# A change to a kernel

A Trainium2 kernel in raw Bass. Each change is traced through the code before it is run; then its result is given, and at the end why.

## The inputs

From the reference program:

~~~python
D_MODEL = 1024
BATCH = 1
SEQ = 512
DEPTH = 2
HEAD_DIM = 64
SWA_Q_HEADS = 8
SWA_KV_HEADS = 2
SWA_GROUP = SWA_Q_HEADS // SWA_KV_HEADS
SWA_WINDOW = 128
MOBA_HEADS = 8
MOBA_BLOCK = 256
MOBA_TOPK = 3
MOBA_Q_CHUNK = 128
HGRN_HEADS = 8
HGRN_DK = D_MODEL // HGRN_HEADS
HGRN_DV = D_MODEL // HGRN_HEADS
HGRN_WIDTH = HGRN_HEADS * HGRN_DK
HGRN_CHUNK = 64
D_FF = 2816
N_EVEN = (DEPTH + 1) // 2
N_ODD = DEPTH // 2
DEEPNORM_ALPHA = (2 * DEPTH) ** 0.25
DEEPNORM_BETA = (8 * DEPTH) ** -0.25
FFN_RES_WEIGHT = 0.5
LN_EPS = 1e-5
RMS_EPS = 1e-6
ATTN_SCALE = HEAD_DIM ** -0.5
SWA_Q_W = SWA_Q_HEADS * HEAD_DIM
SWA_KV_W = SWA_KV_HEADS * HEAD_DIM
MOBA_W = MOBA_HEADS * HEAD_DIM
EVEN_SPLITS = (SWA_Q_W, SWA_Q_W + SWA_KV_W, SWA_Q_W + 2 * SWA_KV_W,
               SWA_Q_W + 2 * SWA_KV_W + MOBA_W, SWA_Q_W + 2 * SWA_KV_W + 2 * MOBA_W)
EVEN_IN_WIDTH = SWA_Q_W + 2 * SWA_KV_W + 3 * MOBA_W
EVEN_OUT_WIDTH = SWA_Q_W + MOBA_W
_drawn_inputs = setup_inputs
def setup_inputs(seed: int = 0) -> dict:
    key = jax.random.key(seed)
    ks = jax.random.split(key, 13)
    f32 = jnp.float32
    def nrm(k, shape, scale):
        return jax.random.normal(k, shape, f32) * scale
    return {
        "x": nrm(ks[0], (BATCH, SEQ, D_MODEL), 1.0),
        "ffn_w1": nrm(ks[1], (DEPTH, 2, D_MODEL, D_FF), D_MODEL ** -0.5),
        "ffn_w3": nrm(ks[2], (DEPTH, 2, D_MODEL, D_FF), D_MODEL ** -0.5),
        "ffn_w2": nrm(ks[3], (DEPTH, 2, D_FF, D_MODEL), D_FF ** -0.5 * DEEPNORM_BETA),
        "ln_g": 1.0 + nrm(ks[4], (DEPTH, 3, D_MODEL), 0.02),
        "ln_b": nrm(ks[5], (DEPTH, 3, D_MODEL), 0.02),
        "attn_w_in": nrm(ks[6], (N_EVEN, D_MODEL, EVEN_IN_WIDTH), D_MODEL ** -0.5),
        "attn_sinks": nrm(ks[7], (N_EVEN, SWA_Q_HEADS), 1.0),
        "attn_w_out": nrm(ks[8], (N_EVEN, EVEN_OUT_WIDTH, D_MODEL), EVEN_OUT_WIDTH ** -0.5 * DEEPNORM_BETA),
        "hgrn_w_in": nrm(ks[9], (N_ODD, D_MODEL, 4 * HGRN_WIDTH), D_MODEL ** -0.5),
        "hgrn_norm_g": 1.0 + nrm(ks[10], (N_ODD, HGRN_DV), 0.02),
        "hgrn_w_out": nrm(ks[11], (N_ODD, HGRN_WIDTH, D_MODEL), HGRN_WIDTH ** -0.5 * DEEPNORM_BETA),
        "hgrn_lower_bounds": nrm(ks[12], (DEPTH, HGRN_WIDTH), 0.1),
    }
def setup_inputs(seed=0):
    import zlib
    import numpy as np
    out = dict(_drawn_inputs(seed))
    spreads = {}
    factors = {'attn_sinks': 8.0, 'hgrn_norm_g': 23.349, 'hgrn_lower_bounds': 8.0}
    for name, (base, spread) in spreads.items():
        noise = np.random.default_rng([zlib.crc32(name.encode()), seed]).standard_normal(out[name].shape)
        drawn = base * np.exp(spread * noise) if base else spread * noise
        out[name] = __import__('jax').numpy.asarray(drawn.astype(out[name].dtype))
    for name, factor in factors.items():
        out[name] = (out[name] * factor).astype(out[name].dtype)
    return out
~~~

## The kernel

This version passes the check below. Parts that the changes do not touch are left out, as marked.

~~~python
import numpy as np
import concourse.bass as bass
from concourse import mybir
from contextlib import ExitStack
F32 = mybir.dt.float32
F32R = mybir.dt.float32r
ALU = mybir.AluOpType
ACT = mybir.ActivationFunctionType
AX = mybir.AxisListType
P = 128
D = 1024
T = 512
# ... lines 13 to 18 left out
RING = 3
HALF = D // 2
# ... lines 21 to 27 left out
HALF_CHUNK = 64
FREE_AT_START = 4
HD = 64
SCALE = HD ** -0.5
SLOPES = [2.0 ** (-8.0 * (i + 1) / 16) for i in range(16)]
WINDOW = 128
FAR = 1.0e30
# ... lines 35 to 39 left out
SIZES = {"ffn": (FFN_RING, 2, 3), "attn": (13, 4, 4), "hgrn": (20, 4, 4)}
PRODUCTS = ["P1", "P2", "P6", "P5", "P7", "P3", "P4"]
# ... lines 42 to 44 left out
RIGHT_USER = {RIGHT[name]: name for name in RIGHT}
RIGHT_HALF = {RIGHT[name]: i % 2 for i, name in enumerate(PRODUCTS)}
LEFT_SLOT = {name: i for i, name in enumerate(["A11", "A12", "S1", "S2", "S3", "S4", "A22"])}
# ... lines 48 to 69 left out
UNITS = [0, 4, 8, 14, 20]
FILLS = {u: (1, (0, 1, 1, 1, 2, 1, 2, 1, 2, 1, 2)[u] if u < 11 else int(u == 12)) for u in range(UNITS[4])}
# ... lines 72 to 74 left out
def mixer_blocks(kind):
    return 2 * sum(name != "down" for name, _ in mixer_slabs(kind))
# ... lines 77 to 81 left out
def mixer_schedule(kind):
    quarters = iter([("quarter", s, c) for s in range(2, len(mixer_slabs(kind)) - 1) for c in range(4)])
    def fill(n):
        return [next(quarters) for _ in range(n)]
    steps = []
    if kind == "attn":
        for u in range(3):
            steps += [("scores", u)] + ([("norm_probs", u - 1)] if u else []) + fill(1)
        for u in range(UNITS[4]):
            steps.append(("turn_probs", u))
            if u + 3 < UNITS[4]:
                steps.append(("scores", u + 3))
            if u + 2 < UNITS[4]:
# ... lines 95 to 98 left out
    for g in range(4):
        own = [("level", g, a) for a in range(0 if g == 0 else 2, 8)] + [("turn_keys", g), ("updates", g)]
        n = 4 * len(MIXER_SLABS[kind][1][g]) - 4
        for at, step in enumerate(own):
            steps += [step] + fill(n * (at + 1) // len(own) - n * at // len(own))
# ... lines 104 to 111 left out
def splits(plan, urgent, reach):
    out = {}
    for at, step in enumerate(plan):
        if step[0] == "quarter" and step[2] == 3:
            near = [i for i in range(at + 1, min(at + 1 + reach, len(plan))) if plan[i][0] in urgent]
            out.setdefault(near[0] if near else at, []).append(step[1] + RING)
# ... lines 118 to 120 left out
def attention_unit(u):
    if u < UNITS[2]:
        return u // 2, SWA_UNITS[u % 2], u % 2, u % 2 == 1
    v = u - UNITS[2]
    return 4 + v // 3, MOBA_UNITS[v % 3], v % 3, v % 3 == 2
def unit_blocks(u):
    return sum(len(keys) for _, keys in attention_unit(u)[1])
def decay_at(m):
    return 2 * T - 4 * T // m
def build_trunk(nc, x_in, w1, w3, w2, ln_g, ln_b, aw_in, sinks, aw_out, hw_in, hnorm, hw_out, lbs_in, out,
# ... lines 131 to 136 left out
    for n, ph in enumerate(phases):
# ... lines 138 to 142 left out
        else:
            for i in range(SIZES[ph[0]][0]):
                slot_of[s0 + i] = free[i % RING]
            n_ = SIZES[ph[0]][0] % RING
            free = free[n_:] + free[:n_]
    before = [[p[0] for p in phases[:n] if p[0] != "ffn"] for n in range(len(phases))]
    block_base = [sum(mixer_blocks(kind) for kind in kinds) for kinds in before]
    out_base = [8 * kinds.count("hgrn") for kinds in before]
    with ExitStack() as ctx:
        def sb(name, shape, dt=F32):
            return ctx.enter_context(nc.sbuf_tensor(name, shape, dt))
        def sem(name):
            return ctx.enter_context(nc.semaphore(name))
        raw = sb("raw", [P, RING, SLAB])
        w_hi = sb("w_hi", [P, RING, SLAB], F32R)
        w_lo = sb("w_lo", [P, RING, SLAB], F32R)
        x = sb("x", [P, NT, D])
        xt_hi = sb("xt_hi", [P, DC, T], F32R)
        xt_lo = sb("xt_lo", [P, DC, T], F32R)
        lng = sb("lng", [P, D])
        lnb = sb("lnb", [P, D])
        stats = sb("stats", [P, 2, 6])
        meanvar = sb("meanvar", [P, NT, 2])
        vareps = sb("vareps", [P, NT])
        rstd = sb("rstd", [P, NT])
        neghalf = sb("neghalf", [P, 8])
        ident = sb("ident", [P, P])
        gate = sb("gate", [P, 2, T])
        hid = sb("hid", [P, 2, T])
        h_hi = sb("h_hi", [P, 2, T], F32R)
        h_lo = sb("h_lo", [P, 2, T], F32R)
        psum = ctx.enter_context(nc.psum_tensor("psum", [P, 8 * T], F32))
        bank = [psum[:, i * T:(i + 1) * T] for i in range(8)]
        with ExitStack() as ffn_only:
            def over(name, shape, dt=F32):
                return ffn_only.enter_context(nc.sbuf_tensor(name, shape, dt))
# ... lines 179 to 186 left out
        arena = sb("arena", [P, ARENA])
        cursor = [0]
        def cut(*shape):
            n = int(np.prod(shape))
            part = arena[:, cursor[0]:cursor[0] + n]
            cursor[0] += n
            assert cursor[0] <= ARENA
            if len(shape) == 2:
                return part.rearrange("p (a b) -> p a b", b=shape[1])
            if len(shape) == 3:
                return part.rearrange("p (a b c) -> p a b c", b=shape[1], c=shape[2])
            return part
        q_t = cut(2, 2, T)
# ... lines 200 to 205 left out
        probs = [probs_two[:, 0, :], probs_two[:, 1, :], hid[:].rearrange("p j t -> p (j t)")]
# ... lines 207 to 220 left out
        block_decay = cut(2 * T)
        squares = block_decay[:, 0:2 * T].rearrange("p (a b) -> p a b", b=P)
        within = cut(2, T)
        within_halves = within.rearrange("p h t -> p (h t)").rearrange("p (x i t) -> p x i t", i=2, t=HALF_CHUNK)
        keys_tok = cut(2, T)
        normed = keys_tok.rearrange("p h n -> p (h n)").rearrange("p (t n) -> p t n", n=GW)
        state = cut(2, 3, P)
        sig_pos, sig_neg = gate, hid
        def last_h(part, j):
            return part[:, 2 * j:2 * j + 2, T // 2:T]
        neg_max = sb("neg_max", [P, 3, 4])
        sums = sb("sums", [P, 4, 4])
        sink_part = sb("sink_part", [P, 4, 4])
        inv_sum = sb("inv_sum", [P, 2, 2, 2])
# ... lines 235 to 240 stand in the diff
        lb_m = sb("lb_m", [P, 8])
        lb_e = sb("lb_e", [P, 2, 8])
        lb_r = sb("lb_r", [P, 8])
        lower = sb("lower", [P, 8])
        span = sb("span", [P, 8])
        pair_mask_f = hid[:, 0, 0:7 * 64].rearrange("p (a b) -> p a b", b=64)
        pair_mask = sb("pair_mask", [P, 7, 64], mybir.dt.uint8)
        mean_sq = sb("mean_sq", [P, 8])
        rms_in = sb("rms_in", [P, 8])
        rms = sb("rms", [P, 8])
        x_loaded = [sem(f"x_loaded{t}") for t in range(NT)]
        x_half_loaded = [sem(f"x_half_loaded{t}") for t in range(2)]
        raw_half_landed = sem("raw_half_landed")
# ... lines 254 to 259 stand in the diff
        lo_ready = sem("lo_ready")
        up1_done = sem("up1_done")
        up3_done = sem("up3_done")
        gate_done = sem("gate_done")
        hid_done = sem("hid_done")
        h_hi_done = sem("h_hi_done")
        h_lo_done = sem("h_lo_done")
        y_done = sem("y_done")
        first_down_of_two = sem("first_down_of_two")
        even_landed = sem("even_landed")
        odd_landed = sem("odd_landed")
        left_summed = sem("left_summed")
        right_summed = sem("right_summed")
        left_hi_ready = sem("left_hi_ready")
        left_lo_ready = sem("left_lo_ready")
# ... lines 275 to 283 left out
        rstd_ready = sem("rstd_ready")
        centred = sem("centred")
        scaled = sem("scaled")
        ln_done = sem("ln_done")
        turn_done = sem("turn_done")
        xt_hi_done = sem("xt_hi_done")
        xt_lo_done = sem("xt_lo_done")
        out_stored = sem("out_stored")
        small_loaded = sem("small_loaded")
        lb_turned = sem("lb_turned")
        lb_exp = sem("lb_exp")
        set_up = sem("set_up")
        masks_step = sem("masks_step")
        proj_done = sem("proj_done")
        proj_kept = sem("proj_kept")
# ... lines 299 to 307 stand in the diff
        probs_t_dve = sem("probs_t_dve")
        probs_normed = sem("probs_normed")
        pair_done = sem("pair_done")
        out_turned = sem("out_turned")
        keys_ready = sem("keys_ready")
        level_done = sem("level_done")
        level_scaled = sem("level_scaled")
        level_kept = sem("level_kept")
        level_merged = sem("level_merged")
        keys_turned = sem("keys_turned")
        keys_tok_ready = sem("keys_tok_ready")
        updates_done = sem("updates_done")
        states_ready = sem("states_ready")
        outputs_done = sem("outputs_done")
        squares_done = sem("squares_done")
# ... lines 323 to 339 left out
        for n, ph in enumerate(phases):
# ... lines 341 to 343 left out
            for i, name in enumerate(names):
# ... lines 345 to 364 left out
        def left_parts(name):
            k = LEFT_SLOT[name]
            if k < 2:
                return [part[:].rearrange("p j t -> p (j t)")[:, k * T:(k + 1) * T].rearrange("p (j t) -> p j t", j=2)
                        for part in (h_hi, h_lo)]
# ... lines 370 to 375 left out
        def right_parts(n, name):
            cols = slice(RIGHT_HALF[name] * SLAB // 2, (RIGHT_HALF[name] + 1) * SLAB // 2)
            return [part[:, spare_slot[n], cols].rearrange("p (c n) -> p c n", c=2) for part in (w_hi, w_lo)]
# ... lines 379 to 384 left out
        def right_free(f, p, name):
            at = PRODUCTS.index(RIGHT_USER[name])
            if at >= 2:
                return product_done, product_count(f, p, PRODUCTS[at - 2])
            if p:
                return product_done, product_count(f, p - 1, ("P4", "P3")[at])
# ... lines 391 to 396 left out
        def _(sp):
# ... lines 398 to 414 left out
            def load_params(n):
# ... lines 416 to 418 left out
                sp.dma_start(lng[:], ln_g[l, k:k + 1, :].broadcast_to([P, D])).then_inc(par_loaded[0], 16)
                sp.dma_start(lnb[:], ln_b[l, k:k + 1, :].broadcast_to([P, D])).then_inc(par_loaded[1], 16)
# ... lines 421 to 433 left out
            def load_small():
                sp.dma_start(sink_b[:], sinks[0:1, :].broadcast_to([P, 8])).then_inc(small_loaded, 16)
# ... lines 436 to 439 left out
            for n, (kind, wi, _, _) in enumerate(phases):
                s0 = bases[n][0]
                if kind == "ffn":
# ... lines 443 to 473 left out
                    for i, src in enumerate((down_slab(c, NG - 3), up_slab(b, NG - 1), down_slab(c, NG - 2),
                                             down_slab(c, NG - 1))):
                        load_slab(s0 + UPS + i, src)
                else:
                    for s, (name, g) in enumerate(mixer_slabs(kind)):
                        if s == RING:
                            load_params(n)
                        if kind == "attn":
                            swa, moba = 8 * HD, 8 * HD + 4 * HD
# ... lines 483 to 500 left out
        def _(pool):
# ... lines 502 to 509 left out
                steps[0] += 1
                pool.wait_ge(masks_step, steps[0])
            def distances(table, tile, keys, window):
                n = len(keys) * P
                then(pool.iota(table, pattern=[[-1, n]], base=(tile - keys[0]) * P, channel_multiplier=1,
                               allow_small_or_imprecise_dtypes=True))
                then(pool.affine_select(out=table, in_=table, compare_op=ALU.is_ge, fill=FAR,
                                        base=(tile - keys[0]) * P, pattern=[[-1, n]], channel_multiplier=1))
                if window:
                    then(pool.affine_select(out=table, in_=table, compare_op=ALU.is_ge, fill=FAR,
                                            base=WINDOW - 1 - (tile - keys[0]) * P, pattern=[[1, n]],
                                            channel_multiplier=-1))
            def attention_tables():
                for table, tiles in [(dist_swa, SWA_UNITS[0] + SWA_UNITS[1])] + list(zip(dist_moba, MOBA_UNITS)):
                    at = 0
                    for tile, keys in tiles:
                        distances(table[:, at:at + len(keys) * P], tile, keys, table is dist_swa)
                        at += len(keys) * P
            then(pool.memset(pair_mask_f, 1.0))
            for a, m in enumerate(LEVELS):
                view = pair_mask_f[:, a, :].rearrange("p (b e) -> p b e", e=m)
                then(pool.affine_select(out=view, in_=view, compare_op=ALU.is_ge, fill=0.0, base=0,
                                        pattern=[[-2 * m, 64 // m], [0, m]], channel_multiplier=1))
                then(pool.affine_select(out=view, in_=view, compare_op=ALU.is_ge, fill=0.0, base=m - 1,
                                        pattern=[[2 * m, 64 // m], [0, m]], channel_multiplier=-1))
            def low(s):
                pool.wait_ge(hi_ready, s + 1)
                for part in range(4):
                    cols = slice(part * SLAB // 4, (part + 1) * SLAB // 4)
                    op = pool.tensor_tensor(w_lo[:, slot_of[s], cols], raw[:, slot_of[s], cols],
                                            w_hi[:, slot_of[s], cols].bitcast(F32), ALU.subtract)
                op.then_inc(lo_ready, 1)
            def norm_powers(n, tiles):
                for t in tiles:
                    pool.wait_ge(var_ready, NT * n + t + 1)
                    pool.tensor_tensor(rstd[:, t:t + 1], vareps[:, t:t + 1], neghalf[:, 0:1],
                                       ALU.pow).then_inc(rstd_ready, 1)
            def shift(n, tiles):
                pool.wait_ge(par_loaded[1], 16 * (n + 1))
                for t in tiles:
                    pool.wait_ge(scaled, t + 1)
                    pool.tensor_tensor(x[:, t, :], x[:, t, :], lnb[:], ALU.add).then_inc(ln_done, 1)
            pool.wait_ge(lo_ready, 2)
            low(2)
            for n, (kind, _, _, _) in enumerate(phases):
                s0 = bases[n][0]
                if kind == "ffn":
                    for j in range(RING, FFN_RING):
                        low(s0 + j)
                    for j, tiles in enumerate(((0, 1), (2, 3), ())):
# ... lines 560 to 563 left out
                        norm_powers(n, tiles)
                        if n == last_phase and j == 0:
                            shift(n, tiles)
                else:
# ... lines 568 to 573 left out
                    for at, step in enumerate(plan):
# ... lines 575 to 577 left out
                        for s in split_at.get(at, ()):
                            if s <= len(slabs) and s0 + s < n_slabs:
                                low(s0 + s)
                    for j, tiles in ((0, (0, 1)), (1, (2, 3)), (2, ())):
# ... lines 582 to 584 left out
                        norm_powers(n, tiles)
        @block.scalar
        def _(act):
            def high(s):
# ... lines 589 to 591 left out
                act.activation(w_hi[:, slot_of[s], :], raw[:, slot_of[s], :], ACT.Copy).then_inc(hi_ready, 1)
            def turn_high(turn, t):
                for b in range(2):
                    act.wait_ge(turn_done, 8 * turn + 2 * t + b + 1)
                    act.activation(xt_hi[:, 4 * b:4 * b + 4, t * P:(t + 1) * P],
                                   bank[4 + 2 * (t % 2) + b].rearrange("p (c n) -> p c n", n=P),
                                   ACT.Copy).then_inc(xt_hi_done, 1)
# ... lines 599 to 604 left out
            def left_high(f, p, name):
# ... lines 606 to 611 left out
                act.activation(left_parts(name)[0], left_source(name), ACT.Copy).then_inc(left_hi_ready, 1)
            def right_high(n, f, p, name):
# ... lines 614 to 618 left out
                act.activation(right_parts(n, name)[0], right_source(n, name), ACT.Copy).then_inc(right_hi_ready, 1)
            def hid_high(src, G, used, count):
                for j in range(2):
                    act.wait_ge(hid_done, 2 * G + j + 1)
                    act.wait_ge(used, count)
                    act.activation(h_hi[:, j, :], src[:, j, :], ACT.Copy).then_inc(h_hi_done, 1)
# ... lines 625 to 630 left out
            def first_turn_high(b):
                for t in range(2):
                    act.wait_ge(turn_done, 2 * b + t + 1)
                    act.activation(xt_hi[:, 4 * b:4 * b + 4, t * P:(t + 1) * P],
                                   bank[4 + 2 * t + b].rearrange("p (c n) -> p c n", n=P),
                                   ACT.Copy).then_inc(xt_hi_done, 1)
            first_turn_high(0)
            act.wait_ge(raw_half_landed, 16)
            act.activation(w_hi[:, 0, 0:SLAB // 2], raw[:, 0, 0:SLAB // 2], ACT.Copy).then_inc(hi_half_ready, 1)
            first_turn_high(1)
            act.wait_ge(raw_landed[0], 16)
            act.activation(w_hi[:, 0, SLAB // 2:SLAB], raw[:, 0, SLAB // 2:SLAB], ACT.Copy).then_inc(hi_ready, 1)
            high(1)
            turn_high(0, 2)
            turn_high(0, 3)
            high(2)
            act.wait_ge(lb_turned, 1)
            act.activation(lb_t[:].rearrange("p l h -> p (l h)"), bank[4][:, 0:16], ACT.Copy).then_inc(lb_exp, 1)
            act.wait_ge(set_up, 2)
            act.activation(lb_e[:], lb_t[:], ACT.Exp).then_inc(lb_exp, 1)
            def keep_block(kind, slabs, s, j, block):
                name, g = slabs[s]
                src = bank[proj_bank(s, j)]
# ... lines 654 to 660 stand in the diff
                elif name == "kv":
                    op = act.activation(v_swa, src.rearrange("p (t n) -> p t n", n=P), ACT.Copy)
                elif name == "kb":
                    op = act.activation(k_moba[:, g % 2, j, :], src, ACT.Copy)
                elif name == "vb":
                    op = act.activation(v_moba[g % 2][:, 2 * j:2 * j + 2, :], two_tiles, ACT.Copy)
                elif name == "f":
                    if g:
                        act.wait_ge(keys_ready, 2 * (g - 1) + j + 1)
                    act.activation(sig_pos[:, j, :], src, ACT.Sigmoid)
                    op = act.activation(sig_neg[:, j, :], src, ACT.Sigmoid, scale=-1.0)
                elif name == "q":
                    op = act.activation(qp[:, g % 2, j, :], src, ACT.Silu)
                elif name == "g":
                    op = act.activation(out_gate[:, g % 2, 2 * j:2 * j + 2, :], two_tiles, ACT.Silu)
                else:
                    op = act.activation(values[:, g % 2, 2 * j:2 * j + 2, :], two_tiles, ACT.Copy)
                op.then_inc(proj_kept, 1)
                if name == "kv" and j == 0:
                    act.wait_ge(kv_halves, 1)
                    act.dma_start(k_swa[HD:P, 0, :], k_swa[0:HD, 0, :]).then_inc(kv_copied[0], 16)
                    act.wait_ge(proj_kept, block + 1)
# ... lines 683 to 696 stand in the diff
                        op = act.activation(sink_part[:, head % 4, tiles[0][0]:tiles[0][0] + 2],
                                            neg_max[:, u % 3, 2 * i:2 * i + 2], ACT.Exp, bias=sink_b[:, head:head + 1])
                op.then_inc(exp_done, 1)
            def probs_first_bank(u):
                act.wait_ge(probs_turned, u + 1)
                act.activation(probs_t[:, u % 2, 0:4 * P], bank[4], ACT.Copy).then_inc(probs_t_act, 1)
            def pair_out_high(pair, K0):
                g, j = divmod(pair, 2)
                act.wait_ge(pair_done, pair + 1)
                src, dst = bank[6 + j], (odd_hi if g % 2 else h_hi)[:, j, :]
                if g == 3:
                    src, dst = src.rearrange("p (c n) -> p c n", c=2), last_h(xt_hi, j)
                elif g == 2:
                    act.wait_ge(y_done, 8 * (K0 + 1))
                act.activation(dst, src, ACT.Copy).then_inc(h_hi_done, 1)
            def turned_out_high(outs, K, last):
                if not outs:
                    act.wait_ge(small_loaded, 48)
                for j in range(2):
# ... lines 716 to 721 left out
                    act.activation(dst, src, ACT.Copy, scale=norm_col[:]).then_inc(h_hi_done, 1)
            for n, (kind, _, _, _) in enumerate(phases):
                s0, K0, H0 = bases[n]
                if kind == "ffn":
# ... lines 726 to 765 left out
                    for j in range(2):
                        act.wait_ge(hid_done, 2 * (G0 + NG))
                        act.activation(last_h(xt_hi, j), hid[:, j, :].rearrange("p (c n) -> p c n", c=2),
                                       ACT.Copy).then_inc(h_hi_done, 1)
# ... lines 770 to 772 left out
                else:
# ... lines 774 to 781 left out
                    for at, step in enumerate(plan):
# ... lines 783 to 793 left out
                        elif step[0] == "turn_keys":
                            for h in range(2):
                                act.wait_ge(keys_turned, 2 * step[1] + h + 1)
                                act.activation(keys_tok[:, h, :], bank[4 + h], ACT.Copy).then_inc(keys_tok_ready, 1)
# ... lines 798 to 805 left out
                        for s in split_at.get(at, ()):
# ... lines 807 to 810 left out
            for t in range(2):
                act.wait_ge(centred, NT * last_phase + t + 1)
                act.wait_ge(rstd_ready, NT * last_phase + t + 1)
                act.activation(x[:, t, :], x[:, t, :], ACT.Copy, scale=rstd[:, t:t + 1]).then_inc(scaled, 1)
        @block.vector
        def _(dve):
            def turn_low(turn, t):
                for b in range(2):
                    dve.wait_ge(xt_hi_done, 8 * turn + 2 * t + b + 1)
                    part = (slice(None), slice(4 * b, 4 * b + 4), slice(t * P, (t + 1) * P))
                    dve.tensor_tensor(xt_lo[part], bank[4 + 2 * (t % 2) + b].rearrange("p (c n) -> p c n", n=P),
                                      xt_hi[part].bitcast(F32), ALU.subtract).then_inc(xt_lo_done, 1)
            def hiddens(G):
                dst = (hid, hid_odd)[G % NG % 2]
                for j in range(2):
                    dve.wait_ge(gate_done, 2 * G + j + 1)
                    dve.wait_ge(up3_done, 2 * G + j + 1)
                    dve.tensor_tensor(dst[:, j, :], bank[2 + j][:], gate[:, j, :], ALU.mult).then_inc(hid_done, 1)
# ... lines 829 to 833 left out
            def left_sum(f, p, name):
                a, b, op, sum_of = {"S1": ("A21", "A22", ALU.add, None), "S3": ("A11", "A21", ALU.subtract, None),
# ... lines 836 to 844 left out
            def right_sum(n, f, p, name):
                a, b, op, sum_of = {"T3": ("B22", "B12", ALU.subtract, None), "T2": ("T3", "B11", ALU.add, "T3"),
# ... lines 847 to 859 left out
            def add_product(f, p, name, b0, targets, weight):
                for t in range(2):
                    dve.wait_ge(product_done, product_count(f, p, name, t))
                    for i, (row, half) in enumerate(targets):
# ... lines 864 to 866 left out
                        dve.scalar_tensor_tensor(out=x_piece(row, t, half), in0=bank[b0 + t][:], scalar=weight / ALPHA,
                                                 in1=x_piece(row, t, half), op0=ALU.mult,
                                                 op1=ALU.add).then_inc(product_added, 1)
            def keep_product(f, p, name, b0, kept, weight):
                for t in range(2):
                    dve.wait_ge(product_done, product_count(f, p, name, t))
                    if p == 0:
                        op = dve.tensor_scalar(kept[:, t, :], bank[b0 + t][:], weight / ALPHA, None, ALU.mult)
                    else:
                        dve.wait_ge(product_added, added_count(f, p - 1, name, t + 1))
                        op = dve.scalar_tensor_tensor(out=kept[:, t, :], in0=bank[b0 + t][:], scalar=weight / ALPHA,
                                                      in1=kept[:, t, :], op0=ALU.mult, op1=ALU.add)
                    op.then_inc(product_added, 1)
            combined = [0]
            def combine_kept(f):
                def add(dst, src):
                    dve.tensor_tensor(dst, dst, src, ALU.add).then_inc(kept_combined, 1)
                    combined[0] += 1
                dve.wait_ge(product_added, added_count(f, NP - 1, "P6", 2))
                for t in range(2):
                    add(kept6[:, t, :], kept1[:, t, :])
                for t in range(2):
                    add(x_piece(0, t, 0), kept1[:, t, :])
                dve.wait_ge(kept_combined, combined[0])
                for row, half in ((0, 1), (1, 0), (1, 1)):
                    for t in range(2):
                        dve.wait_ge(product_added, added_at[row, t, half])
                        add(x_piece(row, t, half), kept6[:, t, :])
                dve.wait_ge(kept_combined, combined[0])
            def add_piece(K, k, weight, banks, ends_mixer=False):
                t, half = divmod(k, 2)
                dve.wait_ge(y_done, 8 * K + k + 1 - 2 * (ends_mixer and k < 4))
                part = x[:, t, half * HALF:(half + 1) * HALF]
                dve.scalar_tensor_tensor(out=part, in0=banks[k % len(banks)][:], scalar=weight / ALPHA, in1=part,
                                         op0=ALU.mult, op1=ALU.add).then_inc(y_added, 1 + (ends_mixer and t == 2))
            chain = [0]
            def then(op):
                op.then_inc(stat_done, 1)
                chain[0] += 1
                dve.wait_ge(stat_done, chain[0])
            def logits(u):
                pair, tiles, k, _ = attention_unit(u)
                width = unit_blocks(u) * P
                table = (dist_swa[:, 3 * P * k:3 * P * k + width] if u < UNITS[2] else dist_moba[k])
                dve.wait_ge(scores_done, u + 1)
# ... lines 912 to 941 stand in the diff
                                bank[5][:, 0:(2 * unit_blocks(u) - 4) * P]).then_inc(probs_t_dve, 1)
            def norm_probs(u):
                pair, tiles, _, _ = attention_unit(u)
                own = (slice(None), slice(2 * (pair % 2), 2 * (pair % 2) + 2), slice(tiles[0][0], tiles[-1][0] + 1))
                inv = inv_sum[:, u % 2, :, 0:len(tiles)]
                dve.wait_ge(exp_done, u + 1)
                dve.wait_ge(probs_normed, u)
                sum_ = sums[own]
                if u < UNITS[2]:
                    then(dve.tensor_tensor(total[:], sum_, sink_part[own], ALU.add))
                    sum_ = total[:]
                then(dve.reciprocal(inv, sum_))
                at = 0
                for i in range(2):
                    for n_, (_, keys) in enumerate(tiles):
                        part = probs[u % 3][:, at:at + len(keys) * P]
                        op = dve.tensor_scalar(part, part, inv_sum[:, u % 2, i, n_:n_ + 1], None, ALU.mult)
                        at += len(keys) * P
                op.then_inc(probs_normed, 1)
            def pair_out_low(pair, H0):
                g, j = divmod(pair, 2)
                dve.wait_ge(h_hi_done, 2 * H0 + pair + 1)
# ... lines 964 to 967 left out
            def decays_and_keys(g, j, first_block):
                head = 2 * g + j
                dve.wait_ge(proj_kept, first_block + blocks_until("hgrn", "f", g) - 1 + j)
                dve.tensor_scalar(decay[:, g % 2, j, :], sig_pos[:, j, :], span[:, head:head + 1],
                                  lower[:, head:head + 1], ALU.mult, ALU.add)
                dve.tensor_scalar(ks[:, g % 2, j, :], sig_neg[:, j, :], span[:, head:head + 1], None,
                                  ALU.mult).then_inc(keys_ready, 1)
            def level(g, a):
                q_, k_, par = qp[:, g % 2], ks[:, g % 2], g % 2
                dve.wait_ge(level_done, 8 * g + a + 1)
                if a == 0:
                    for i in range(2):
                        rows = slice(i * HALF_CHUNK, (i + 1) * HALF_CHUNK)
                        dve.tensor_tensor(within_halves[rows, :, i, :],
                                          bank[2][rows, :].rearrange("p (x t) -> p x t", t=HALF_CHUNK),
                                          ident[rows, None, rows].broadcast_to([HALF_CHUNK, 8, HALF_CHUNK]), ALU.mult)
                    dve.tensor_tensor(q_, q_, decay[:, par], ALU.mult).then_inc(level_scaled, 1)
# ... lines 985 to 987 left out
                n_ = T // (2 * m)
# ... lines 989 to 994 left out
                dve.tensor_tensor(qv, qv, old[:, :, 0:1].broadcast_to([P, 2 * n_, m]), ALU.mult)
                dve.tensor_tensor(kv, kv, old[:, :, 1:2].broadcast_to([P, 2 * n_, m]),
                                  ALU.mult).then_inc(level_scaled, 1)
                dve.tensor_tensor(block_decay[:, decay_at(2 * m):decay_at(2 * m) + 2 * n_], old[:, :, 0],
                                  old[:, :, 1], ALU.mult).then_inc(level_kept, 1)
# ... lines 1000 to 1004 left out
                else:
                    n_ = HALF_CHUNK // (2 * m)
                    for i in range(2):
# ... lines 1008 to 1010 left out
                        op = dve.copy_predicated(dst, own.rearrange("p (b e) -> p b e", e=m)[:, None, :, :]
                                                 .broadcast_to([HALF_CHUNK, 8, n_, m]),
                                                 bank[2 + a % 2][rows, 0:8 * HALF_CHUNK // 2]
                                                 .rearrange("p (x b e) -> p x b e", b=n_, e=m))
                op.then_inc(level_merged, 1)
                dve.wait_ge(level_kept, 7 * g + a)
            def states(g):
                dve.wait_ge(updates_done, g + 1)
                for c in range(3):
                    for h in range(2):
# ... lines 1021 to 1023 left out
                        else:
                            whole = block_decay[:, decay_at(P) + 4 * h + c:decay_at(P) + 4 * h + c + 1]
                            op = dve.scalar_tensor_tensor(out=state[:, h, c, :], in0=state[:, h, c - 1, :],
                                                          scalar=whole, in1=upd, op0=ALU.mult, op1=ALU.add)
# ... lines 1028 to 1030 left out
            def mean_squares(g):
                dve.wait_ge(squares_done, 2 * g + 2)
                then(dve.tensor_reduce(mean_sq[:], squares, AX.X, ALU.add))
                dve.tensor_scalar(rms_in[:], mean_sq[:], 1.0 / P, RMS_EPS, ALU.mult, ALU.add).then_inc(rms_asked, 1)
            def norm_outputs(g, first_block):
# ... lines 1036 to 1038 left out
                for t in range(NT):
                    for h in range(2):
                        op = dve.scalar_tensor_tensor(
# ... lines 1042 to 1044 left out
                            op0=ALU.mult, op1=ALU.mult)
                op.then_inc(normed_ready, 1)
            def turned_out_low(g, H0):
                for j in range(2):
# ... lines 1049 to 1052 left out
                    dve.scalar_tensor_tensor(out=low_, in0=src, scalar=norm_col[:], in1=high_.bitcast(F32),
                                             op0=ALU.mult, op1=ALU.subtract).then_inc(h_lo_done, 1)
            def last_down_and_norm(n, K, weight):
# ... lines 1056 to 1058 left out
                def moments(t):
# ... lines 1060 to 1064 left out
                    dve.tensor_scalar(vareps[:, t:t + 1], meanvar[:, t, 1:2], LN_EPS, None,
                                      ALU.add).then_inc(var_ready, 1)
                def normalise(t):
# ... lines 1068 to 1070 left out
                    dve.scalar_tensor_tensor(out=x[:, t, :], in0=x[:, t, :], scalar=meanvar[:, t, 0:1],
                                             in1=lng[:], op0=ALU.subtract, op1=ALU.mult).then_inc(centred, 1)
                    dve.wait_ge(centred, NT * n + t + 1)
                    dve.wait_ge(rstd_ready, NT * n + t + 1)
                    dve.scalar_tensor_tensor(out=x[:, t, :], in0=x[:, t, :], scalar=rstd[:, t:t + 1],
                                             in1=lnb[:], op0=ALU.mult, op1=ALU.add).then_inc(ln_done, 1)
# ... lines 1077 to 1079 left out
                def centre(t):
                    dve.scalar_tensor_tensor(out=x[:, t, :], in0=x[:, t, :], scalar=meanvar[:, t, 0:1],
                                             in1=lng[:], op0=ALU.subtract, op1=ALU.mult).then_inc(centred, 1)
                def normalise_halves(t):
                    dve.wait_ge(rstd_ready, NT * n + t + 1)
                    for half in range(2):
                        cols = slice(half * HALF, (half + 1) * HALF)
                        dve.scalar_tensor_tensor(out=x[:, t, cols], in0=x[:, t, cols], scalar=rstd[:, t:t + 1],
                                                 in1=lnb[:, cols], op0=ALU.mult, op1=ALU.add).then_inc(ln_done, 1)
# ... lines 1089 to 1125 left out
            def first_turn_low(b):
                for t in range(2):
                    dve.wait_ge(xt_hi_done, 2 * b + t + 1)
                    part = (slice(None), slice(4 * b, 4 * b + 4), slice(t * P, (t + 1) * P))
                    dve.tensor_tensor(xt_lo[part], bank[4 + 2 * t + b].rearrange("p (c n) -> p c n", n=P),
                                      xt_hi[part].bitcast(F32), ALU.subtract).then_inc(xt_lo_done, 1)
            def first_low_half(half, ready, done):
                dve.wait_ge(ready, 1)
                cols = slice(half * SLAB // 2, (half + 1) * SLAB // 2)
                dve.tensor_tensor(w_lo[:, 0, cols], raw[:, 0, cols], w_hi[:, 0, cols].bitcast(F32),
                                  ALU.subtract).then_inc(done, 1)
            first_turn_low(0)
            first_low_half(0, hi_half_ready, lo_half_ready)
            first_turn_low(1)
            first_low_half(1, hi_ready, lo_ready)
            first_low(1)
            turn_low(0, 2)
# ... lines 1143 to 1148 stand in the diff
                              ALU.subtract).then_inc(set_up, 1)
            dve.wait_ge(lb_exp, 2)
            dve.tensor_tensor(lb_m[:], lb_e[:, 0, :], lb_e[:, 1, :], ALU.add).then_inc(set_up, 1)
            dve.wait_ge(set_up, 3)
            dve.reciprocal(lb_r[:], lb_m[:]).then_inc(set_up, 1)
            dve.wait_ge(set_up, 4)
            dve.tensor_tensor(lower[:], lb_e[:, 1, :], lb_r[:], ALU.mult)
            dve.tensor_tensor(span[:], lb_e[:, 0, :], lb_r[:], ALU.mult)
            dve.wait_ge(small_loaded, 48)
            dve.tensor_scalar(neg_sink[:], sink_b[:], -1.0, None, ALU.mult)
            dve.wait_ge(masks_step, MASK_STEPS)
            dve.tensor_copy(pair_mask[:], pair_mask_f).then_inc(set_up, 1)
            dve.wait_ge(set_up, 5)
            for n, (kind, _, _, weight) in enumerate(phases):
                s0, K0, H0 = bases[n]
# ... lines 1164 to 1255 left out
        def _(pe):
# ... lines 1257 to 1286 left out
            def product(n, f, p, name, b0):
# ... lines 1288 to 1291 left out
                at = PRODUCTS.index(name)
                q, last_user = (p, PRODUCTS[at - 2]) if at >= 2 else (p - 1, ("P4", "P3")[at])
# ... lines 1294 to 1302 left out
            def keep_clock(times):
                for _ in range(times):
# ... lines 1305 to 1383 left out
            def last_downs(n, s, K, H):
                def part(which, tiles):
                    slot = slot_of[s + which]
                    for t in tiles:
# ... lines 1388 to 1399 left out
                part(0, (0, 1))
                pe.wait_ge(lo_ready, s + 2)
                pe.wait_ge(h_lo_done, 2 * H + 2)
                part(1, (0, 1))
                part(0, (2, 3)).then_inc(first_down_of_two, 1)
                if n < last_phase:
                    turn(n + 1, 0)
                part(1, (2,))
                if n < last_phase:
                    turn(n + 1, 1)
                part(1, (3,))
            def token_tiles(out_, slot, tiles, n_, first_col):
                for t in tiles:
                    at = t * n_ % T
                    tok = slice(t * P, (t + 1) * P)
                    for c in range(DC):
                        cols = slice(c * GW + first_col, c * GW + first_col + n_)
                        mm = three(out_[:, at:at + n_], (xt_hi[:, c, tok], xt_lo[:, c, tok]),
                                   (w_hi[:, slot, cols], w_lo[:, slot, cols]), c == 0, c == DC - 1)
                return mm
            def mixer_first_two(s0, slabs):
                def first_two(s, half, tiles):
                    for j in tiles:
# ... lines 1423 to 1431 left out
            def ffn_first_two(s0):
                def first_two(s, half, tiles):
                    tok = slice(half * T // 2, (half + 1) * T // 2)
                    for j in tiles:
# ... lines 1436 to 1445 left out
                if half == 0:
                    pe.wait_ge(proj_kept, block - 1)
                out_ = bank[j]
                token_major = name in ("v", "g", "vb")
                if not token_major:
                    for c in range(4 * half, 4 * half + 4):
                        cols = slice(c * GW + j * P, c * GW + (j + 1) * P)
                        mm = three(out_, (w_hi[:, slot, cols], w_lo[:, slot, cols]),
                                   (xt_hi[:, c, :], xt_lo[:, c, :]), c == 0, c == DC - 1)
                else:
                    mm = token_tiles(out_, slot, [2 * j + half], GW, 0)
                if half == 1:
                    mm.then_inc(proj_done, 1)
            def scores(u, blocks_needed):
# ... lines 1460 to 1466 stand in the diff
                    pe.wait_ge(kv_copied[1], 16)
                at = 0
                for tile, keys in tiles:
                    for i in range(2):
                        rows = slice(i * HD, (i + 1) * HD)
                        kt = k_swa[rows, g, :] if pair < 4 else k_moba[rows, g % 2, pair % 2, :]
                        mm = pe.matmul(psum[:, (2 + i) * T + at:(2 + i) * T + at + len(keys) * P],
                                       q_t[rows, g % 2, pair % 2, tile * P:(tile + 1) * P],
                                       kt[:, keys[0] * P:(keys[-1] + 1) * P], start=True, stop=True)
                    at += len(keys) * P
                mm.then_inc(scores_done, 1)
            def turn_probs(u):
                blocks = 2 * unit_blocks(u)
                pe.wait_ge(probs_normed, u + 1)
# ... lines 1481 to 1483 left out
                for b in range(blocks):
                    mm = pe.transpose(psum[:, 4 * T + b * P:4 * T + (b + 1) * P],
                                      probs[u % 3][:, b * P:(b + 1) * P], ident[:])
                mm.then_inc(probs_turned, 1)
            def weigh_values(u, blocks_needed, H0):
                pair, tiles, _, ends = attention_unit(u)
# ... lines 1490 to 1492 left out
                if pair >= 2:
                    pe.wait_ge(h_lo_done, 2 * H0 + pair - 1)
                b = 0
                for tile, keys in tiles:
                    for key in keys:
                        for i in range(2):
                            head = 2 * pair + i
                            v_ = v_swa[:, key, (head // 4) * HD:(head // 4 + 1) * HD] if head < 8 else \
                                v_moba[(head // 4) % 2][:, key, (head % 4) * HD:(head % 4 + 1) * HD]
                            at = (i * unit_blocks(u) + b) * P
                            mm = pe.matmul(bank[6 + pair % 2][i * HD:(i + 1) * HD, tile * P:(tile + 1) * P], v_,
                                           probs_t[:, u % 2, at:at + P], start=key == keys[0], stop=key == keys[-1])
# ... lines 1505 to 1507 left out
            def level_products(g, a, blocks_needed):
# ... lines 1509 to 1516 left out
                for x_ in range(8):
                    h, c = divmod(x_, 4)
                    for i in range(1 if m == HALF_CHUNK else 2):
                        keys = slice(c * P + i * HALF_CHUNK, c * P + (i + 1) * HALF_CHUNK)
                        if a == 0:
                            n_, rhs = HALF_CHUNK, qp[:, g % 2, h, keys]
                        elif m == HALF_CHUNK:
                            n_, rhs = HALF_CHUNK, qp[:, g % 2, h, c * P + m:(c + 1) * P]
                        else:
                            n_ = HALF_CHUNK // 2
                            rhs = qp[:, g % 2, h, keys].rearrange("p (b two e) -> p b two e", two=2, e=m)[:, :, 1, :]
                        out_ = bank[2 + a % 2][i * HALF_CHUNK:(i + 1) * HALF_CHUNK, x_ * n_:(x_ + 1) * n_]
                        mm = pe.matmul(out_, ks[:, g % 2, h, keys], rhs, start=True, stop=True)
# ... lines 1530 to 1565 left out
            for n, (kind, _, _, _) in enumerate(phases):
# ... lines 1567 to 1653 left out
~~~

## The check

Each version is built for the chip and then run in the instruction-level simulator with its race detector on. The run must end, and the outputs must be finite and agree with the reference within bounds. A version can fail by a data race, a semaphore race, a deadlock, NaN or inf, wrong values, a read of memory that it has not written, or a refusal by the build. The simulator fills memory that was never written with NaN and refuses most reads of bytes that still belong to an earlier tile.

## Change 1, to the kernel above

~~~diff
--- before.py
+++ after.py
@@ -235,6 +235,7 @@
         total = sb("total", [P, 2, 2])
         sink_b = sb("sink_b", [P, 8])
         neg_sink = sb("neg_sink", [P, 8])
+        q_scale = sb("q_scale", [P, 8])
         norm_col = sb("norm_col", [P, 1])
         lb_rows = sb("lb_rows", [16, P])
         lb_t = sb("lb_t", [P, 2, 8])
@@ -254,6 +255,7 @@
         hi_half_ready = sem("hi_half_ready")
         lo_half_ready = sem("lo_half_ready")
         ident_zeroed = sem("ident_zeroed")
+        q_scale_set = sem("q_scale_set")
         consts_ready = sem("consts_ready")
         raw_landed = [sem(f"raw_landed{i}") for i in range(RING)]
         hi_ready = sem("hi_ready")
@@ -299,9 +301,7 @@
         kv_halves = sem("kv_halves")
         kv_copied = [sem(f"kv_copied{i}") for i in range(2)]
         scores_done = sem("scores_done")
-        scores_kept = sem("scores_kept")
-        max_ready = sem("max_ready")
-        neg_max_ready = sem("neg_max_ready")
+        logits_ready = sem("logits_ready")
         exp_done = sem("exp_done")
         probs_turned = sem("probs_turned")
         probs_t_act = sem("probs_t_act")
@@ -654,7 +654,10 @@
                 two_tiles = src.rearrange("p (t n) -> p t n", n=GW)
                 act.wait_ge(proj_done, block + 1)
                 if name == "q" and kind == "attn":
-                    op = act.activation(q_t[:, g % 2, j, :], src, ACT.Copy, scale=SCALE)
+                    if g == 0 and j == 0:
+                        act.wait_ge(q_scale_set, 16)
+                    op = act.activation(q_t[:, g % 2, j, :], src, ACT.Copy,
+                                        scale=q_scale[:, 2 * g + j:2 * g + j + 1])
                 elif name == "kv" and j == 0:
                     act.activation(k_swa[0:HD, 0, :], src[0:HD, :], ACT.Copy).then_inc(kv_halves, 1)
                     op = act.activation(k_swa[HD:P, 1, :], src[HD:P, :], ACT.Copy)
@@ -683,14 +686,14 @@
                     act.dma_start(k_swa[0:HD, 1, :], k_swa[HD:P, 1, :]).then_inc(kv_copied[1], 16)
             def exponentials(u):
                 pair, tiles, _, _ = attention_unit(u)
-                act.wait_ge(neg_max_ready, u + 1)
+                act.wait_ge(logits_ready, u + 1)
                 at = 0
                 for i in range(2):
                     head = 2 * pair + i
                     for n_, (tile, keys) in enumerate(tiles):
                         part = probs[u % 3][:, at:at + len(keys) * P]
                         k = i * len(tiles) + n_
-                        op = act.activation(part, part, ACT.Exp, bias=neg_max[:, u % 3, k:k + 1],
+                        op = act.activation(part, part, ACT.Exp, bias=neg_max[:, u % 3, k:k + 1], scale=-1.0,
                                             accum_out=sums[:, head % 4, tile:tile + 1])
                         at += len(keys) * P
                     if head < 8:
@@ -912,30 +915,16 @@
                 if u >= 3:
                     dve.wait_ge(probs_turned, u - 2)
                 for i in range(2):
-                    op = dve.scalar_tensor_tensor(out=probs[u % 3][:, i * width:(i + 1) * width], in0=table,
-                                                  scalar=-SLOPES[2 * pair + i],
-                                                  in1=psum[:, (2 + i) * T:(2 + i) * T + width],
-                                                  op0=ALU.mult, op1=ALU.add)
-                op.then_inc(scores_kept, 1)
-                dve.wait_ge(scores_kept, u + 1)
-                both = probs[u % 3][:, 0:2 * width]
-                if len(tiles) == 1 or len(tiles[0][1]) == len(tiles[1][1]):
-                    n_ = 2 * len(tiles)
-                    op = dve.tensor_reduce(neg_max[:, u % 3, 0:n_], both.rearrange("p (a n) -> p a n", a=n_), AX.X,
-                                           ALU.max, negate=True)
-                else:
-                    split = len(tiles[0][1]) * P
-                    heads = both.rearrange("p (h n) -> p h n", h=2)
-                    per_tile = neg_max[:, u % 3, :].rearrange("p (h n) -> p h n", h=2)
-                    dve.tensor_reduce(per_tile[:, :, 0], heads[:, :, 0:split], AX.X, ALU.max, negate=True)
-                    op = dve.tensor_reduce(per_tile[:, :, 1], heads[:, :, split:], AX.X, ALU.max, negate=True)
-                if u < UNITS[2]:
-                    op.then_inc(max_ready, 1)
-                    dve.wait_ge(max_ready, u + 1)
-                    per_head = neg_max[:, u % 3, :].rearrange("p (h n) -> p h n", h=2)
-                    op = dve.tensor_tensor(per_head, per_head,
-                                           neg_sink[:, 2 * pair:2 * pair + 2][:, :, None].broadcast_to([P, 2, 2]), ALU.min)
-                op.then_inc(neg_max_ready, 1)
+                    at = 0
+                    for n_, (_, keys) in enumerate(tiles):
+                        wide, k = len(keys) * P, i * len(tiles) + n_
+                        op = dve.tensor_tensor_reduce(
+                            out=probs[u % 3][:, i * width + at:i * width + at + wide], in0=table[:, at:at + wide],
+                            in1=psum[:, (2 + i) * T + at:(2 + i) * T + at + wide], scale=SLOPES[2 * pair + i],
+                            scalar=neg_sink[:, 2 * pair + i:2 * pair + i + 1] if u < UNITS[2] else FAR,
+                            op0=ALU.add, op1=ALU.min, accum_out=neg_max[:, u % 3, k:k + 1])
+                        at += wide
+                op.then_inc(logits_ready, 1)
             def probs_second_bank(u):
                 dve.wait_ge(probs_turned, u + 1)
                 dve.tensor_copy(probs_t[:, u % 2, 4 * P:2 * unit_blocks(u) * P],
@@ -1143,6 +1132,10 @@
             turn_low(0, 3)
             dve.wait_ge(lb_exp, 1)
             dve.memset(stats[:], 0.0).then_inc(y_added, FREE_AT_START)
+            for pair in range(8):
+                for i in range(2):
+                    dve.memset(q_scale[i * HD:(i + 1) * HD, pair:pair + 1],
+                               -SCALE / SLOPES[2 * pair + i]).then_inc(q_scale_set, 1)
             dve.tensor_tensor(lb_m[:], lb_t[:, 0, :], lb_t[:, 1, :], ALU.max).then_inc(set_up, 1)
             dve.wait_ge(set_up, 1)
             dve.tensor_tensor(lb_t[:], lb_t[:], lb_m[:, None, :].broadcast_to([P, 2, 8]),
@@ -1460,7 +1453,7 @@
                 pair, tiles, _, _ = attention_unit(u)
                 g = pair // 2
                 if u:
-                    pe.wait_ge(scores_kept, u)
+                    pe.wait_ge(logits_ready, u)
                 pe.wait_ge(proj_kept, blocks_needed)
                 if u == 0:
                     pe.wait_ge(kv_copied[0], 16)
~~~

### Trace

1. The hunks, in order.
- New SBUF tensor `q_scale` [128, 8] fp32, 32 bytes per partition.
- New semaphore `q_scale_set`.
- `scores_kept`, `max_ready`, `neg_max_ready` give way to `logits_ready`.
- `keep_block`: the q copy from `bank[proj_bank(s, j)]` into `q_t` takes pointer scale `q_scale[:, 2*g+j]`, behind `q_scale_set >= 16`.
- `exponentials`: waits on `logits_ready`; the main Exp gains `scale=-1.0`.
- `logits`: one `tensor_tensor_reduce` per head and tile reads banks 2 and 3, the tables and `neg_sink`, writes `probs[u % 3]` and `neg_max[:, u % 3, k]`, and raises `logits_ready`.
- DVE set-up: sixteen memsets of `q_scale`.
- `scores` on PE waits on `logits_ready >= u`.

2. Is `q_scale` written in full before its first read? The loop runs pair 0..7, i 0..1, over partitions 0-63 and 64-127 of column `pair`. That is 16 disjoint pieces covering [128, 8], each with `then_inc(q_scale_set, 1)`, so the count ends at 16. ACT waits `q_scale_set >= 16` at g = 0, j = 0, and only all sixteen increments reach that value. Later q copies follow in ACT's strict FIFO queue. Start partitions 0 and 64 are quadrant starts, and an SBUF [128, 1] fp32 column is a legal pointer scale for ACTIVATE.

3. Does every q slab find its column? `scores` reads `q_t[rows, g % 2, pair % 2, ...]` with `g = pair // 2`, so pair = 2g + j. With g from 0 to 3 the columns run 0..7. Rows `i*HD:(i+1)*HD` carry head `2*pair + i` in both `scores` and the memset, so each head gets its own slope. The slab list that numbers g is left out; the `pair_out_high` branches `g == 2` and `g == 3` show g running to 3 for attention.

4. Can the memsets stall anything? They sit after `dve.wait_ge(lb_exp, 1)` and need nothing further. ACT raises `lb_exp` before the phase loop, and its wait on `q_scale_set` lies inside that loop, so no cycle forms. Their neighbours, the `stats` memset and the `lb_m` max, touch other tensors.

5. Does the arithmetic match? Write s for SCALE·q·k, m for the slope and d for the distance. PSUM now holds -s/m. The names `op0=ALU.add` and `scale` give out = (d - s/m)·m = d·m - s, which is the negated logit. The accumulator takes the min with seed `neg_sink` or FAR, giving -max(logit, sink), the value the old code left in `neg_max`. The Trainium skill's page "ScalarE: Activation LUTs" states that ACTIVATE computes func(scale·in + bias), so the Exp gives exp(logit - max). The sink Exp reads `neg_max` with bias `sink_b` and is unchanged in meaning. The Trainium skill does not say where `tensor_tensor_reduce` applies its scale; under the reading above the values agree.

6. Masked entries and rounding. A masked d is 1e30, and slopes run from 2^-0.5 to 2^-8, so out lies between 3.9e27 and 7.1e29. That is finite, and its exponential is 0. For MoBA the seed 1e30 exceeds any real entry, and each printed table has a diagonal entry d = 0. The largest factor is 0.125·256 = 32. Odd-index slopes are powers of two; the others add a few fp32 roundings to logits of order ten, which is small.

7. Offsets. For tiles with key counts a and b, width = (a+b)·128. Head i writes `probs` at i·width + at, and reads the table at `at` and PSUM at (2+i)·512 + at. `scores` writes PSUM at those same offsets. `exponentials` runs `at` through head 0 and on into head 1, reaching width at i = 1, and uses the same k = i·len(tiles) + n_. With two tiles k reaches 3, inside [128, 3, 4]. Each instruction has one PSUM input.

8. Counts on `logits_ready`. There is one increment per unit, on the last op, for u = 0..19, ending at 20. `scores(0)` has no wait. `scores(1)` waits 1, `scores(10)` waits 10 and `scores(19)` waits 19, each being the unit that last read banks 2 and 3. `exponentials(u)` waits u + 1, up to 20. PE's wait now falls at the end of `logits(u-1)`, which needs only `scores_done >= u` and `probs_turned >= u - 3`. `mixer_schedule` places `turn_probs(u)` before `scores(u+3)`, so both are issued earlier on PE and no cycle appears.

9. Does the single increment cover the earlier ops of the unit? The page "PSUM — Partial Sum Buffer" states that the VectorE queue is strict FIFO and that an engine-attached increment fires on completion. The page "VectorE: DVE Perf Modes" warns that a same-engine read after write needs a semaphore, and that an accumulator output is a second instruction. No op inside `logits` reads another's output. The up to four ops write disjoint `probs` ranges and disjoint `neg_max` columns. Their consumer is ACT, behind the increment attached to the last op, which finishes after the earlier ones in the in-order pipe. How the builder attaches the increment across the two halves is not printed, and the verdict does not lean on it.

10. Waits removed: DVE's own `scores_kept >= u+1` and `max_ready >= u+1`. They guarded the reduce reading `probs` and the min reading `neg_max`, and both reads are gone. Did they also shield a neighbour? After `logits` DVE may run `norm_probs`, which waits `exp_done` and `probs_normed` itself, or `probs_second_bank`, which waits `probs_turned` and reads bank 5. Neither uses what `logits` writes without its own wait.

11. Overwrite of `probs[u % 3]` and `neg_max[:, u % 3]` at u >= 3. The kept line `dve.wait_ge(probs_turned, u - 2)` means `turn_probs(u-3)` is done. That waited `probs_normed >= u-2`, and `norm_probs(u-3)` waited `exp_done >= u-2`. For u = 3 all three values are 1, and for u = 19 they are 17. So ACT's reads of the slot and DVE's own scaling are complete before the new writes.

12. `neg_sink` is now a pointer scalar in units 0..7, heads 0..7. DVE writes it during set-up, ahead of the `pair_mask` copy and `dve.wait_ge(set_up, 5)`, long before unit 0. Both it and the table start at partition 0, and with one SBUF tensor input the two-quadrant hang condition cannot arise.

13. Weighing. No race, cycle, unwritten read or index fault follows from the printed lines. The riskiest new access is ACT's read of `neg_max` and `probs` written by the fused ops, closed by `act.wait_ge(logits_ready, u + 1)`. Next comes the read of `q_scale`, closed by `act.wait_ge(q_scale_set, 16)`. The remaining doubt lies in the builder's handling of `tensor_tensor_reduce` with a pointer seed and min, which could be refused or scale differently. The forecast is a pass.

Verdict before the run: it passes the check (chance of passing: 72 in 100).

### Result

The version passed the check. It also gave the right result on a Trainium2 chip.

## Why change 1 passed

A near version failed with a data race:

~~~text
RaceCondition: Serialization hazard (Pool instruction with Q7 core 4 writing SBUF partitions 64-79 then Pool instruction with Q7 core 0 writing SBUF partitions 64-79): the earlier instruction is Pool instruction #8 and engine Pool is only synchronized with Pool instructions through #6 when the current instruction issues; two Q7 cores both reading, or both writing, the same 16 SBUF partitions at the same time can corrupt data and hang the Pool engine (seen on trn2 hardware). Make the Pool engine wait for the earlier instruction's completion before it issues the current one.
Earlier instruction:
[cut]
~~~

From that version to this one:

~~~diff
--- before.py
+++ after.py
@@ -526,8 +526,4 @@
                         distances(table[:, at:at + len(keys) * P], tile, keys, table is dist_swa)
                         at += len(keys) * P
-            for pair in range(8):
-                for i in range(2):
-                    pool.memset(q_scale[i * HD:(i + 1) * HD, pair:pair + 1],
-                                -SCALE / SLOPES[2 * pair + i]).then_inc(q_scale_set, 1)
             then(pool.memset(pair_mask_f, 1.0))
             for a, m in enumerate(LEVELS):
@@ -1137,4 +1133,8 @@
             dve.wait_ge(lb_exp, 1)
             dve.memset(stats[:], 0.0).then_inc(y_added, FREE_AT_START)
+            for pair in range(8):
+                for i in range(2):
+                    dve.memset(q_scale[i * HD:(i + 1) * HD, pair:pair + 1],
+                               -SCALE / SLOPES[2 * pair + i]).then_inc(q_scale_set, 1)
             dve.tensor_tensor(lb_m[:], lb_t[:, 0, :], lb_t[:, 1, :], ALU.max).then_inc(set_up, 1)
             dve.wait_ge(set_up, 1)
~~~

The weak point is the new table `q_scale`, filled by sixteen half-height memsets on `q_scale[i * HD:(i + 1) * HD, pair:pair + 1]`, with no wait between them. The passing version issues them as `dve.memset`, and `act.wait_ge(q_scale_set, 16)` holds the first q copy until all sixteen complete.

The near version issued the same loop as `pool.memset`, just ahead of `then(pool.memset(pair_mask_f, 1.0))`. In a Pool compute instruction the Q7 cores are counted from the operand's start partition. A memset starting at partition 64 gives partitions 64-79 to core 0; a 128-partition instruction starting at 0 gives them to core 4. The message names these two writers. The later one, core 0 on partitions 64-79, is an `i = 1` memset; the earlier one, core 4 on those partitions, starts at partition 0, and its line is not printed.

The deciding rule comes from the message: two Q7 cores writing the same 16 partitions at once can corrupt data and hang Pool, whatever the bytes. The Trainium skill's "GPSIMD Engine Reference" adds that consecutive Pool instructions are no barrier between cores. The printed Pool compute lines of the passing kernel all start at partition 0. Moving the loop to VectorE removes the hazard; the result was also right on the chip.

The trace in hindsight. Steps 2 and 8 to 11 decided it, and their semaphore counts hold. The trace never named the engine choice for the memsets as the safeguard.

Step 6 holds: `SLOPES[i]` is 2^(-(i+1)/2), so the odd-index slopes are powers of two. Step 8 is loosely worded: a count of u on `logits_ready` marks the end of unit u - 1, the last reader of banks 2 and 3.

Step 3 rested on the left-out slab list. Step 5 guessed where `tensor_tensor_reduce` applies `scale`, and step 9 left the increment across the accumulator halves open. The pass settles the build's acceptance, the scale reading and the race detector's view of that increment; the chip run gave right values.

To carry over. When a change adds Pool instructions whose operand starts at a partition other than 0, work out which Q7 core writes each 16 partitions and check for a completion wait against neighbouring Pool instructions with another start. Disjoint bytes do not close that hazard.
